# Half-width GEMMs: the high-weight products with both parts of the split activation issued as one matmul

A Trainium2 kernel in Tile, reviewed for correctness before it was run.

## The reference

~~~python
import jax, jax.numpy as jnp
from jax import lax
import numpy as np
D_MODEL = 1024
BATCH = 1
SEQ = 512
DEPTH = 2
D_FF = 2816
LRU_WIDTH = 1024
LRU_HEADS = 4
LRU_HEAD_DIM = LRU_WIDTH // LRU_HEADS
LRU_CONV = 4
LRU_PAD = (2, 1)
LRU_C = 8.0
SC_WIDTH = 512
SC_CONV = 3
SC_PAD = (1, 1)
SGU_WIDTH = 512
SGU_HEADS = 4
SGU_HEAD_DIM = SGU_WIDTH // SGU_HEADS
CHUNK = 128
N_BRANCH = 3
EPS = 1e-6
_PART = (LRU_WIDTH, LRU_WIDTH, SC_WIDTH, SC_WIDTH, SC_WIDTH,
         SGU_WIDTH, SGU_WIDTH, N_BRANCH * D_MODEL)
D_IN = sum(_PART)
SPLIT_POINTS = tuple(int(p) for p in np.cumsum(_PART)[:-1])
kernel_name = "hybrid_rglru_shortconv_sgu_encoder"
def rmsnorm(x, g):
    xf = x.astype(jnp.float32)
    y = xf * lax.rsqrt(jnp.mean(xf * xf, axis=-1, keepdims=True) + EPS)
    return y.astype(x.dtype) * g
def layernorm(x, g, b):
    xf = x.astype(jnp.float32)
    mu = jnp.mean(xf, axis=-1, keepdims=True)
    var = jnp.mean(jnp.square(xf - mu), axis=-1, keepdims=True)
    return ((xf - mu) * lax.rsqrt(var + EPS)).astype(x.dtype) * g + b
def swiglu(h, w_gate, w_up, w_down):
    return (jax.nn.silu(h @ w_gate) * (h @ w_up)) @ w_down
def depthwise_conv(x, w, pad):
    c = x.shape[-1]
    return lax.conv_general_dilated(
        x, w[:, None, :], window_strides=(1,), padding=[pad],
        dimension_numbers=("NWC", "WIO", "NWC"), feature_group_count=c)
def _lin_combine(left, right):
    a_l, b_l = left
    a_r, b_r = right
    return a_l * a_r, a_r * b_l + b_r
def rg_lru(x, w_a, b_a, w_x, b_x, lam, reverse):
    bsz, s, wdt = x.shape
    xh = x.reshape(bsz, s, LRU_HEADS, LRU_HEAD_DIM)
    r = jax.nn.sigmoid(jnp.einsum("bshd,hde->bshe", xh, w_a).reshape(bsz, s, wdt) + b_a)
    i = jax.nn.sigmoid(jnp.einsum("bshd,hde->bshe", xh, w_x).reshape(bsz, s, wdt) + b_x)
    log_a = (-LRU_C * jax.nn.softplus(-lam.astype(jnp.float32))) * r.astype(jnp.float32)
    a = jnp.exp(log_a)
    u = (i * x).astype(jnp.float32) * jnp.sqrt(-jnp.expm1(2.0 * log_a))
    _, h = lax.associative_scan(_lin_combine, (a, u), reverse=reverse, axis=1)
    return h.astype(x.dtype)
def spatial_gating(u, v, ln_g, ln_b, w_s, b_s):
    u = jax.nn.gelu(u)
    v = layernorm(jax.nn.gelu(v), ln_g, ln_b)
    bsz, s, _ = v.shape
    vc = v.reshape(bsz, s // CHUNK, CHUNK, SGU_HEADS, SGU_HEAD_DIM)
    mixed = jnp.einsum("gpq,bnqgc->bnpgc", w_s, vc) + b_s.T[:, :, None]
    return u * mixed.reshape(bsz, s, SGU_WIDTH)
def mixer_block(h, w_in, lru_conv_w, lru_conv_b, lru_wa, lru_ba, lru_wx, lru_bx,
                lru_lambda, lru_w_out, sc_conv_w, sc_w_out, sgu_ln_g, sgu_ln_b,
                sgu_w_s, sgu_b, sgu_w_out, w_o):
    z = h @ w_in
    lru_gate, lru_x, sc_b, sc_c, sc_x, sgu_u, sgu_v, merge = jnp.split(z, SPLIT_POINTS, axis=-1)
    xc = depthwise_conv(lru_x, lru_conv_w, LRU_PAD) + lru_conv_b
    h_fwd = rg_lru(xc, lru_wa[0], lru_ba[0], lru_wx[0], lru_bx[0], lru_lambda[0], reverse=False)
    h_bwd = rg_lru(xc, lru_wa[1], lru_ba[1], lru_wx[1], lru_bx[1], lru_lambda[1], reverse=True)
    y_a = ((h_fwd + h_bwd) * jax.nn.gelu(lru_gate)) @ lru_w_out
    y_b = (sc_b * depthwise_conv(sc_c * sc_x, sc_conv_w, SC_PAD)) @ sc_w_out
    y_c = spatial_gating(sgu_u, sgu_v, sgu_ln_g, sgu_ln_b, sgu_w_s, sgu_b) @ sgu_w_out
    g = jax.nn.sigmoid(merge).reshape(*merge.shape[:-1], N_BRANCH, D_MODEL)
    m = g[..., 0, :] * y_a + g[..., 1, :] * y_b + g[..., 2, :] * y_c
    return m @ w_o
def setup_inputs(seed: int = 0) -> dict:
    key = jax.random.key(seed)
    ks = iter(jax.random.split(key, 32))
    L, D, F = DEPTH, D_MODEL, D_FF
    def w(shape, fan_in):
        return jax.random.normal(next(ks), shape, jnp.float32) * (fan_in ** -0.5)
    def gain(shape):
        return 1.0 + 0.02 * jax.random.normal(next(ks), shape, jnp.float32)
    def bias(shape):
        return 0.02 * jax.random.normal(next(ks), shape, jnp.float32)
    a0 = jax.random.uniform(next(ks), (L, 2, LRU_WIDTH), jnp.float32, 0.9, 0.999)
    s0 = a0 ** (1.0 / LRU_C)
    lru_lambda = jnp.log(s0) - jnp.log1p(-s0)
    return {
        "x": jax.random.normal(next(ks), (BATCH, SEQ, D), jnp.float32),
        "ffn1_pre_g": gain((L, D)),
        "ffn1_w_gate": w((L, D, F), D),
        "ffn1_w_up": w((L, D, F), D),
        "ffn1_w_down": w((L, F, D), F),
        "ffn1_post_g": gain((L, D)),
        "mix_pre_g": gain((L, D)),
        "w_in": w((L, D, D_IN), D),
        "lru_conv_w": w((L, LRU_CONV, LRU_WIDTH), LRU_CONV),
        "lru_conv_b": bias((L, LRU_WIDTH)),
        "lru_wa": w((L, 2, LRU_HEADS, LRU_HEAD_DIM, LRU_HEAD_DIM), LRU_HEAD_DIM),
        "lru_ba": bias((L, 2, LRU_WIDTH)),
        "lru_wx": w((L, 2, LRU_HEADS, LRU_HEAD_DIM, LRU_HEAD_DIM), LRU_HEAD_DIM),
        "lru_bx": bias((L, 2, LRU_WIDTH)),
        "lru_lambda": lru_lambda,
        "lru_w_out": w((L, LRU_WIDTH, D), LRU_WIDTH),
        "sc_conv_w": w((L, SC_CONV, SC_WIDTH), SC_CONV),
        "sc_w_out": w((L, SC_WIDTH, D), SC_WIDTH),
        "sgu_ln_g": gain((L, SGU_WIDTH)),
        "sgu_ln_b": bias((L, SGU_WIDTH)),
        "sgu_w_s": w((L, SGU_HEADS, CHUNK, CHUNK), CHUNK),
        "sgu_b": bias((L, SGU_HEADS, CHUNK)),
        "sgu_w_out": w((L, SGU_WIDTH, D), SGU_WIDTH),
        "w_o": w((L, D, D), D),
        "mix_post_g": gain((L, D)),
        "ffn2_pre_g": gain((L, D)),
        "ffn2_w_gate": w((L, D, F), D),
        "ffn2_w_up": w((L, D, F), D),
        "ffn2_w_down": w((L, F, D), F),
        "ffn2_post_g": gain((L, D)),
    }
def reference(x, ffn1_pre_g, ffn1_w_gate, ffn1_w_up, ffn1_w_down, ffn1_post_g,
              mix_pre_g, w_in, lru_conv_w, lru_conv_b, lru_wa, lru_ba, lru_wx, lru_bx,
              lru_lambda, lru_w_out, sc_conv_w, sc_w_out, sgu_ln_g, sgu_ln_b,
              sgu_w_s, sgu_b, sgu_w_out, w_o, mix_post_g,
              ffn2_pre_g, ffn2_w_gate, ffn2_w_up, ffn2_w_down, ffn2_post_g):
    for l in range(DEPTH):
        f1 = swiglu(rmsnorm(x, ffn1_pre_g[l]), ffn1_w_gate[l], ffn1_w_up[l], ffn1_w_down[l])
        x = x + 0.5 * rmsnorm(f1, ffn1_post_g[l])
        mx = mixer_block(rmsnorm(x, mix_pre_g[l]), w_in[l], lru_conv_w[l], lru_conv_b[l],
                         lru_wa[l], lru_ba[l], lru_wx[l], lru_bx[l], lru_lambda[l],
                         lru_w_out[l], sc_conv_w[l], sc_w_out[l], sgu_ln_g[l], sgu_ln_b[l],
                         sgu_w_s[l], sgu_b[l], sgu_w_out[l], w_o[l])
        x = x + rmsnorm(mx, mix_post_g[l])
        f2 = swiglu(rmsnorm(x, ffn2_pre_g[l]), ffn2_w_gate[l], ffn2_w_up[l], ffn2_w_down[l])
        x = x + 0.5 * rmsnorm(f2, ffn2_post_g[l])
    return x
_first_inputs = setup_inputs
def setup_inputs(seed=0):
    import zlib
    import numpy as np
    out = dict(_first_inputs(seed))
    spreads = {}
    factors = {'ffn1_post_g': 2.987,
     'lru_ba': 64.0,
     'lru_bx': 57.195,
     'sgu_ln_g': 18.926,
     'sgu_ln_b': 17.671,
     'sgu_b': 17.719,
     'ffn2_pre_g': 3.929,
     'ffn2_post_g': 5.98,
     'mix_post_g': 3.2}
    for name, (base, spread) in spreads.items():
        noise = np.random.default_rng([zlib.crc32(name.encode()), seed]).standard_normal(out[name].shape)
        drawn = base * np.exp(spread * noise) if base else spread * noise
        out[name] = __import__('jax').numpy.asarray(drawn.astype(out[name].dtype))
    for name, factor in factors.items():
        out[name] = (out[name] * factor).astype(out[name].dtype)
    return out
_narrow_inputs = setup_inputs
def setup_inputs(seed=0):
    out = dict(_narrow_inputs(seed))
    wider = {'lru_conv_b': 4.11, 'lru_wa': 3.13, 'lru_ba': 3.51, 'lru_lambda': 3.05, 'ffn2_post_g': 3.3}
    for name, times in wider.items():
        mean = out[name].mean()
        out[name] = (mean + times * (out[name] - mean)).astype(out[name].dtype)
    return out
_drawn_inputs = setup_inputs
def setup_inputs(seed=0):
    import zlib
    import numpy as np
    out = dict(_drawn_inputs(seed))
    spreads = {}
    factors = {}
    for name, (base, spread) in spreads.items():
        noise = np.random.default_rng([zlib.crc32(name.encode()), seed]).standard_normal(out[name].shape)
        drawn = base * np.exp(spread * noise) if base else spread * noise
        out[name] = __import__('jax').numpy.asarray(drawn.astype(out[name].dtype))
    for name, factor in factors.items():
        out[name] = (out[name] * factor).astype(out[name].dtype)
    return out
~~~

## The kernel before

This version passed the check below.

~~~python
from contextlib import ExitStack
import numpy as np
import concourse.bass as bass
import concourse.tile as tile
from concourse import mybir
from concourse._compat import with_exitstack
F32 = mybir.dt.float32
F32R = mybir.dt.float32r
AF = mybir.ActivationFunctionType
ALU = mybir.AluOpType
PSUM = bass.MemoryType.PSUM
L = 2
ROOTS = "natural_log_exp_and_others"
P = 128
S = 512
D = 1024
KD = D // P
FF = 2816
HS = 256
GROUPS = (7, 7, 8)
SKEW = 3
AHEAD = 4
LEAD = 3
EPS = 1e-6
HALVES = (slice(0, HS), slice(HS, S))
FULL = slice(0, S)
O_GATE, O_LX, O_SB, O_SC, O_SX, O_U, O_V, O_M = 0, 1024, 2048, 2560, 3072, 3584, 4096, 4608
C_F1PRE, C_F1POST, C_MPRE, C_MPOST, C_F2PRE, C_F2POST = 0, 8, 16, 24, 32, 40
C_CW, C_CB, C_BA, C_BX, C_LAM, C_SCW = 48, 80, 88, 104, 120, 136
NC = 148
def plan():
    units = []
    for l in range(L):
        for f in (1, 2):
            if f == 2:
                units += [(("in", l, O_LX + 128 * c), 1024) for c in range(8)]
                units += [(("v", l, j), 1024) for j in range(4)]
                for t in range(4):
                    units += [(("in", l, o + 128 * t), 1024) for o in (O_SC, O_SX, O_SB)]
                units += [(("in", l, O_U + 128 * g), 1024) for g in range(4)]
                for i in range(4):
                    units.append((("br", "sc_w_out", l, 2 * i), 1024))
                    units += [(("in", l, O_M + 1024 + 128 * (2 * i + j)), 1024) for j in range(2)]
                for h in range(4):
                    units += [(("rg", l, h, d), 1024) for d in range(2)]
                    units += [(("in", l, O_GATE + 128 * (2 * h + j)), 1024) for j in range(2)]
                    units.append((("br", "sgu_w_out", l, 2 * h), 1024))
                    units += [(("in", l, O_M + 2048 + 128 * (2 * h + j)), 1024) for j in range(2)]
                for d in range(8):
                    units.append((("in", l, O_M + 128 * d), 1024))
                    units.append((("sq", "lru_w_out", l, d), 1024))
                units += [(("sq", "w_o", l, d), 1024) for d in range(8)]
            m0 = 0
            for g in GROUPS:
                for m in range(m0, m0 + g):
                    units += [((w, f, l, m), 1024) for w in ("gate", "up")]
                units += [(("down", f, l, m0, g, d), g * 128) for d in range(8)]
                m0 += g
    return units
def unit_array(key, a):
    kind = key[0]
    if kind == "in":
        _, l, c = key
        w = a["w_in"][l][:, c:c + 128]
    elif kind in ("gate", "up"):
        _, f, l, m = key
        w = a[f"ffn{f}_w_{kind}"][l][:, 128 * m:128 * m + 128]
    elif kind == "sq":
        _, n, l, d = key
        w = a[n][l][:, 128 * d:128 * d + 128]
    elif kind == "down":
        _, f, l, m0, g, d = key
        w = a[f"ffn{f}_w_down"][l][128 * m0:128 * (m0 + g), 128 * d:128 * d + 128]
    elif kind == "v":
        _, l, j = key
        w = a["w_in"][l][256 * j:256 * j + 256, O_V:O_V + 512]
    elif kind == "br":
        _, n, l, d = key
        w = a[n][l][:, 128 * d:128 * d + 256].reshape(4, P, 2, 128)
        return w.transpose(1, 2, 0, 3)
    elif kind == "rg":
        _, l, h, d = key
        w = np.stack([a["lru_wa"][l, d, h], a["lru_wx"][l, d, h]]).reshape(2, 2, P, 256)
        return w.transpose(2, 0, 1, 3)
    return w.reshape(-1, P, w.shape[-1]).transpose(1, 0, 2)
def per_channel(v):
    return v.reshape(-1, P).T
def layouts(a):
    units = plan()
    flat = np.empty(sum(n for _, n in units) * P, np.float32)
    o = 0
    for key, n in units:
        flat[o:o + P * n].reshape(P, n)[:] = unit_array(key, a).reshape(P, n)
        o += P * n
    cst = np.empty((P, L * NC), np.float32)
    for l in range(L):
        parts = [a[n][l] for n in ("ffn1_pre_g", "ffn1_post_g", "mix_pre_g", "mix_post_g", "ffn2_pre_g", "ffn2_post_g")]
        parts += [a["lru_conv_w"][l], a["lru_conv_b"][l], a["lru_ba"][l], a["lru_bx"][l], a["lru_lambda"][l], a["sc_conv_w"][l]]
        cst[:, l * NC:(l + 1) * NC] = np.concatenate([per_channel(v) for v in parts], axis=1)
    rows = np.stack([np.stack([a["sgu_ln_g"][l], a["sgu_ln_b"][l], a["sgu_b"][l].reshape(-1)]) for l in range(L)])
    ws = np.ascontiguousarray(a["sgu_w_s"].transpose(3, 0, 1, 2)).reshape(P, L * 512)
    xt = a["x"][0].T.reshape(KD, P, S).transpose(1, 0, 2)
    return {
        "xt": np.ascontiguousarray(xt), "cst": cst, "rows": rows.reshape(1, -1).copy(), "ws": ws, "wp": flat,
    }
class Weights:
    def __init__(self, nc, wp, raw_p, slot_p, ahead):
        self.nc, self.wp, self.raw_p, self.slot_p = nc, wp, raw_p, slot_p
        self.units = plan()
        self.loaded, self.n, self.used, self.off, self.ahead = 0, 0, 0, 0, ahead
        self.raw = []
        self.ready = {}
    def load(self):
        n = self.units[self.loaded][1]
        raw = self.raw_p.tile([P, 1024], F32, tag="raw", name="raw")[:, :n]
        self.nc.sync.dma_start(out=raw, in_=self.wp[self.off:self.off + P * n].rearrange("(p n) -> p n", p=P))
        self.raw.append(raw)
        self.loaded += 1
        self.off += P * n
    def prep(self):
        if not self.raw:
            self.load()
        raw, n = self.raw.pop(0), self.units[self.n][1]
        w = self.slot_p.tile([P, 2, 1024], F32R, tag="slot", name="w")
        hi, lo = w[:, 0, :n], w[:, 1, :n]
        high = self.nc.scalar.activation(out=hi, in_=raw, func=AF.Copy)
        low = self.nc.vector.tensor_tensor(out=lo, in0=raw, in1=hi.bitcast(F32), op=ALU.subtract)
        self.ready[self.n] = w
        self.n += 1
        return high, low
    def take(self, key):
        assert self.units[self.used][0] == key, (self.units[self.used], key)
        while self.n < len(self.units) and self.n <= self.used + self.ahead:
            self.prep()
        self.used += 1
        return self.ready.pop(self.used - 1)
@with_exitstack
def trunk(ctx: ExitStack, tc: tile.TileContext, xt: bass.AP, cst: bass.AP, rows: bass.AP, ws: bass.AP, wp: bass.AP, out: bass.AP):
    nc = tc.nc
    const = ctx.enter_context(tc.tile_pool(name="const", bufs=1))
    slot_p = ctx.enter_context(tc.tile_pool(name="slots", bufs=21))
    raw_p = ctx.enter_context(tc.tile_pool(name="raws", bufs=3))
    tmp = ctx.enter_context(tc.tile_pool(name="tmp", bufs=12))
    row_p = ctx.enter_context(tc.tile_pool(name="rowp", bufs=1))
    ps_p = ctx.enter_context(tc.tile_pool(name="psp", bufs=7, space=PSUM))
    st_p = ctx.enter_context(tc.tile_pool(name="stp", bufs=1, space=PSUM))
    def t2(name, dt=F32):
        return tmp.tile([P, S], dt, tag="t2", name=name)
    def bank(name="ps"):
        return ps_p.tile([P, S], F32, tag="ps", name=name)
    def pairs(name, n):
        tiles = []
        def at(k, part, ts=FULL):
            while len(tiles) <= k // 2:
                tiles.append(slot_p.tile([P, 2, 2, S], F32R, tag="slot", name=name))
            return tiles[k // 2][:, k % 2, part, ts]
        return at
    wt = Weights(nc, wp, raw_p, slot_p, ahead=AHEAD)
    x = [slot_p.tile([P, 4, S], F32, tag="slot", name="x") for _ in range(2)]
    c = const.tile([P, L * NC], F32, name="c")
    nc.sync.dma_start(out=c, in_=cst)
    for ts in HALVES:
        for k in range(0, KD, 2):
            nc.sync.dma_start(out=x[k // 4][:, k % 4:k % 4 + 2, ts], in_=xt[:, k:k + 2, ts])
            if ts is HALVES[0] and k in (2, 6):
                wt.load()
    nc.scalar.preload_act_table_set(ROOTS)
    ones = const.tile([P, P], F32, name="ones")
    nc.vector.memset(ones, 1.0 / D)
    def col(l, j):
        return c[:, l * NC + j:l * NC + j + 1]
    def after(a, b):
        tc.add_manual_dep(a.ins, b.ins.name, mybir.DependencyInfo(mybir.DependencyClass.NoSync, mybir.DependencyReason.DATA), reason="table set")
    def halved():
        for l in range(L):
            for j in (C_F1POST, C_F2POST):
                v = c[:, l * NC + j:l * NC + j + 8]
                nc.vector.tensor_scalar(out=v, in0=v, scalar1=0.5, scalar2=None, op0=ALU.mult)
    def derived(last):
        n = 16
        lam = const.tile([P, L, n], F32, name="lam")
        for l in range(L):
            v = nc.vector.tensor_copy(out=lam[:, l], in_=c[:, l * NC + C_LAM:l * NC + C_LAM + n])
            after(v, last)
        neg, s, w, w2, q = (const.tile([P, L, n], F32, name=f"d{i}") for i in range(5))
        nc.scalar.activation(out=s, in_=lam, func=AF.Abs)
        nc.scalar.activation(out=s, in_=s, func=AF.Sigmoid, scale=-1.0)
        nc.vector.tensor_scalar(out=neg, in0=lam, scalar1=-1.0, scalar2=0.0, op0=ALU.mult, op1=ALU.max)
        nc.vector.tensor_scalar(out=w, in0=s, scalar1=-1.0, scalar2=2.0, op0=ALU.mult, op1=ALU.add)
        nc.vector.reciprocal(out=w, in_=w)
        nc.vector.tensor_tensor(out=w, in0=w, in1=s, op=ALU.mult)
        nc.vector.tensor_tensor(out=w2, in0=w, in1=w, op=ALU.mult)
        terms = 9
        nc.vector.memset(q, 1.0 / (2 * terms - 1))
        for i in range(terms - 2, -1, -1):
            nc.vector.tensor_tensor(out=q, in0=q, in1=w2, op=ALU.mult)
            nc.vector.tensor_scalar(out=q, in0=q, scalar1=1.0 / (2 * i + 1), scalar2=None, op0=ALU.add)
        nc.vector.tensor_tensor(out=q, in0=q, in1=w, op=ALU.mult)
        nc.vector.scalar_tensor_tensor(out=q, in0=q, scalar=2.0, in1=neg, op0=ALU.mult, op1=ALU.add)
        pos = const.tile([P, L, n], F32, name="cpos")
        ngt = const.tile([P, L, n], F32, name="cneg")
        nc.vector.tensor_scalar(out=pos, in0=q, scalar1=8.0, scalar2=None, op0=ALU.mult)
        nc.vector.tensor_scalar(out=ngt, in0=q, scalar1=-8.0, scalar2=None, op0=ALU.mult)
        return pos, ngt
    later = []
    def mm3(ps, w_hi, w_lo, a_hi, a_lo, first, last):
        nc.tensor.matmul(out=ps, lhsT=w_hi, rhs=a_hi, start=first, stop=False)
        nc.tensor.matmul(out=ps, lhsT=w_hi, rhs=a_lo, start=False, stop=False)
        mm = nc.tensor.matmul(out=ps, lhsT=w_lo, rhs=a_hi, start=False, stop=last)
        for wait in list(later):
            wait[0] -= 1
            if wait[0] <= 0:
                if wait[0] == 0:
                    after(wait[1], mm)
                later.remove(wait)
    def gemm(ps, w, a, n, ts=FULL, base=0, ks=None):
        for k in ks or range(n):
            o = base + 128 * k
            mm3(ps, w[:, 0, o:o + 128], w[:, 1, o:o + 128], a(k, 0, ts), a(k, 1, ts), k == 0, k == n - 1)
    def split(dst, k, src, ts=FULL):
        nc.scalar.activation(out=dst(k, 0, ts), in_=src, func=AF.Copy)
        nc.vector.tensor_tensor(out=dst(k, 1, ts), in0=src, in1=dst(k, 0, ts).bitcast(F32), op=ALU.subtract)
    def roots(anchor):
        load = nc.scalar.preload_act_table_set(ROOTS)
        after(load, anchor)
        return load
    def rstd(acc, r, load, steps):
        ps = st_p.tile([P, S], F32, tag="st", name="st")[:, :HS]
        mm = nc.tensor.matmul(out=ps, lhsT=ones, rhs=acc, start=True, stop=True)
        later.append([steps, mm])
        t = t2("rt")
        r0, sq = t[:, :HS], t[:, HS:]
        ln = nc.scalar.activation(out=r0, in_=ps, func=AF.Ln)
        if load is not None:
            after(ln, load)
        nc.scalar.activation(out=r0, in_=r0, func=AF.Exp, scale=-0.5)
        square = nc.scalar.activation(out=sq, in_=r0, func=AF.Square)
        nc.vector.scalar_tensor_tensor(out=sq, in0=sq, scalar=-0.5, in1=ps, op0=ALU.mult, op1=ALU.mult)
        nc.vector.scalar_tensor_tensor(out=r, in0=sq, scalar=1.5, in1=r0, op0=ALU.add, op1=ALU.mult)
        return square
    E8 = EPS * D / P
    PAIRS = [(k // 4, slice(k % 4, k % 4 + 2)) for k in range(0, KD, 2)]
    def bc(v):
        return v[:, None, :].to_broadcast([P, 2, HS])
    def post(fa, acc, ts, load, store):
        r = t2("r1")[:, :HS]
        rstd(acc[:, ts], r, load, 0 if store else 4 if ts is HALVES[0] else 9)
        for n, (i, js) in enumerate(PAIRS):
            f, xi = fa[i][:, js, ts], x[i][:, js, ts]
            nc.vector.tensor_tensor(out=f, in0=f, in1=bc(r), op=ALU.mult)
            nc.vector.tensor_tensor(out=xi, in0=xi, in1=f, op=ALU.add)
            if store:
                nc.sync.dma_start(out=out[:, 2 * n:2 * n + 2, ts], in_=xi)
    def cut(n, l, g, xn, ts, y):
        for k in (2 * n, 2 * n + 1):
            yk, gk = y[:, k % 2], col(l, g + k)
            nc.scalar.activation(out=xn(k, 0, ts), in_=yk, func=AF.Copy, scale=gk)
            nc.vector.scalar_tensor_tensor(out=xn(k, 1, ts), in0=yk, scalar=gk, in1=xn(k, 0, ts).bitcast(F32), op0=ALU.mult, op1=ALU.subtract)
    def scale(ts, scratch, r, steps, load=False):
        tot = scratch[0][:, 0:2, ts]
        for n, (i, js) in enumerate(PAIRS):
            sq = scratch[i][:, js, ts]
            last = nc.scalar.activation(out=sq, in_=x[i][:, js, ts], func=AF.Square)
            if n:
                nc.vector.tensor_tensor(out=tot, in0=tot, in1=sq, op=ALU.add)
        nc.vector.scalar_tensor_tensor(out=tot[:, 0], in0=tot[:, 0], scalar=E8, in1=tot[:, 1], op0=ALU.add, op1=ALU.add)
        return rstd(tot[:, 0], r, roots(last) if load else None, steps)
    def pre(l, g, xn, ts, scratch):
        r = t2("r2")[:, :HS]
        scale(ts, scratch, r, 36)
        for n, (i, js) in enumerate(PAIRS):
            y = scratch[i][:, js, ts]
            nc.vector.tensor_tensor(out=y, in0=x[i][:, js, ts], in1=bc(r), op=ALU.mult)
            cut(n, l, g, xn, ts, y)
    def ffn(l, f, xn, rn, fa, end, first):
        gp = C_F1POST if f == 1 else C_F2POST
        acc = t2("acc")
        m0 = 0
        def hidden(m, h, wg, wu, ts, n, first=None):
            pg, pu = bank("pg"), bank("pu")
            gemm(pg[:, :n], wg, xn, KD, ts)
            gemm(pu[:, :n], wu, xn, KD, ts)
            before = first and first()
            sg = t2("sg")
            nc.vector.tensor_tensor(out=sg[:, :n], in0=rn[:, ts], in1=pg[:, :n], op=ALU.mult)
            silu = nc.scalar.activation(out=sg[:, :n], in_=sg[:, :n], func=AF.Silu)
            if before:
                after(silu, before)
            nc.vector.tensor_tensor(out=sg[:, :n], in0=sg[:, :n], in1=pu[:, :n], op=ALU.mult)
            nc.vector.tensor_tensor(out=sg[:, :n], in0=sg[:, :n], in1=rn[:, ts], op=ALU.mult)
            split(h, m, sg[:, :n], ts)
        for gi, g in enumerate(GROUPS):
            h = pairs("h", g)
            skew = SKEW if gi == 0 else 0
            ws_ = []
            for m in range(skew):
                ws_.append((wt.take(("gate", f, l, m0 + m)), wt.take(("up", f, l, m0 + m))))
                hidden(m, h, *ws_[m], HALVES[0], HS, first if m == 0 else None)
            for m in range(skew):
                hidden(m, h, *ws_[m], HALVES[1], HS)
            for m in range(skew, g):
                hidden(m, h, wt.take(("gate", f, l, m0 + m)), wt.take(("up", f, l, m0 + m)), FULL, S)
            last = gi == len(GROUPS) - 1
            if not last:
                for d in range(8):
                    w = wt.take(("down", f, l, m0, g, d))
                    ps = bank("pd")
                    gemm(ps, w, h, g)
                    dst = fa[d // 4][:, d % 4, :]
                    if gi == 0:
                        nc.scalar.activation(out=dst, in_=ps, func=AF.Copy)
                    else:
                        add = nc.vector.tensor_tensor(out=dst, in0=dst, in1=ps, op=ALU.add)
                        if not decay:
                            decay.extend(derived(add))
            else:
                out_halves(l, gp, g, h, ("down", f, l, m0, g), fa, acc, True, end)
            m0 += g
    def out_halves(l, gp, g, h, key, fa, acc, add, end):
        ws_ = []
        for s, ts in enumerate(HALVES):
            early = []
            if s == 0:
                for d in range(LEAD):
                    ws_.append(wt.take(key + (d,)))
                    early.append(bank("po")[:, :HS])
                    gemm(early[d], ws_[d], h, g, ts, ks=range(g - 1))
                for d in range(LEAD):
                    gemm(early[d], ws_[d], h, g, ts, ks=[g - 1])
            for d in range(8):
                if d < len(early):
                    ps = early[d]
                else:
                    if s == 0:
                        ws_.append(wt.take(key + (d,)))
                    ps = bank("po")[:, :HS]
                    gemm(ps, ws_[d], h, g, ts)
                dst = fa[d // 4][:, d % 4, ts]
                sq = acc[:, ts] if d == 0 else t2("sq")[:, :HS]
                if add:
                    nc.vector.tensor_tensor(out=dst, in0=dst, in1=ps, op=ALU.add)
                    nc.scalar.activation(out=sq, in_=dst, func=AF.Square)
                    cp = nc.scalar.activation(out=dst, in_=dst, func=AF.Copy, scale=col(l, gp + d))
                else:
                    nc.scalar.activation(out=sq, in_=ps, func=AF.Square)
                    cp = nc.scalar.activation(out=dst, in_=ps, func=AF.Copy, scale=col(l, gp + d))
                if s == 0 and d == 5:
                    load = roots(cp)
                if d == 1:
                    nc.vector.scalar_tensor_tensor(out=acc[:, ts], in0=acc[:, ts], scalar=E8, in1=sq, op0=ALU.add, op1=ALU.add)
                elif d > 1:
                    nc.vector.tensor_tensor(out=acc[:, ts], in0=acc[:, ts], in1=sq, op=ALU.add)
            end(s, acc, load if s == 0 else None)
    def mixer(l, xn, fa, end):
        rw = slot_p.tile([P, 4, 512], F32, tag="slot", name="rw")
        for i in range(3):
            o = (3 * l + i) * 512
            nc.sync.dma_start(out=rw[:, i], in_=rows[0:1, o:o + 512].to_broadcast([P, 512]))
        nc.sync.dma_start(out=rw[:, 3], in_=ws[:, 512 * l:512 * l + 512])
        lng, lnb, wsT = rw[:, 0], rw[:, 1], rw[:, 3]
        xraw = [slot_p.tile([P, 4, S], F32, tag="slot", name="xraw") for _ in range(2)]
        ws_ = []
        for s, ts in enumerate(HALVES):
            for ct in range(8):
                if s == 0:
                    ws_.append(wt.take(("in", l, O_LX + 128 * ct)))
                ps = bank("px")[:, :HS]
                gemm(ps, ws_[ct], xn, KD, ts)
                nc.scalar.activation(out=xraw[ct // 4][:, ct % 4, ts], in_=ps, func=AF.Copy)
        vn = slot_p.tile([P, 4, S], F32, tag="slot", name="vn")
        pv = [bank("pv") for _ in range(4)]
        for j in range(4):
            w = wt.take(("v", l, j))
            for n in range(4):
                tn = slice(128 * n, 128 * n + 128)
                for k in range(2):
                    kk = 2 * j + k
                    wk = slice(512 * k, 512 * k + 512)
                    first, last = kk == 0, kk == KD - 1
                    nc.tensor.matmul(out=pv[n], lhsT=xn(kk, 0, tn), rhs=w[:, 0, wk], start=first, stop=False)
                    nc.tensor.matmul(out=pv[n], lhsT=xn(kk, 0, tn), rhs=w[:, 1, wk], start=False, stop=False)
                    nc.tensor.matmul(out=pv[n], lhsT=xn(kk, 1, tn), rhs=w[:, 0, wk], start=False, stop=last)
        st = row_p.tile([P, 4, 6], F32, name="st")
        ag = row_p.tile([P, 4, 2], F32, name="ag")
        sd = row_p.tile([P, 4, 3], F32, name="sd")
        for n in range(4):
            nc.scalar.activation(out=vn[:, n], in_=pv[n], func=AF.Gelu_apprx_tanh)
            nc.vector.bn_stats(out=st[:, n], in_=vn[:, n])
            nc.vector.bn_aggr(out=ag[:, n], in_=st[:, n])
        var, s0, s1, s2 = ag[:, :, 1], sd[:, :, 0], sd[:, :, 1], sd[:, :, 2]
        nc.vector.tensor_scalar(out=s2, in0=var, scalar1=EPS, scalar2=None, op0=ALU.add)
        nc.scalar.activation(out=s0, in_=s2, func=AF.Sqrt)
        nc.vector.reciprocal(out=s0, in_=s0)
        nc.vector.tensor_tensor(out=s1, in0=s0, in1=s0, op=ALU.mult)
        nc.vector.scalar_tensor_tensor(out=s1, in0=s1, scalar=-0.5, in1=s2, op0=ALU.mult, op1=ALU.mult)
        nc.vector.scalar_tensor_tensor(out=s0, in0=s1, scalar=1.5, in1=s0, op0=ALU.add, op1=ALU.mult)
        for n in range(4):
            v = vn[:, n]
            nc.vector.tensor_scalar(out=v, in0=v, scalar1=ag[:, n, 0:1], scalar2=sd[:, n, 0:1], op0=ALU.subtract, op1=ALU.mult)
            nc.vector.tensor_tensor(out=v, in0=v, in1=lng, op=ALU.mult)
            nc.vector.tensor_tensor(out=v, in0=v, in1=lnb, op=ALU.add)
        xc = pairs("xc", 8)
        def conv(ct):
            src, dst = xraw[ct // 4][:, ct % 4, :], t2("conv")
            def w(k):
                return col(l, C_CW + 8 * k + ct)
            nc.vector.tensor_scalar(out=dst, in0=src, scalar1=w(2), scalar2=col(l, C_CB + ct), op0=ALU.mult, op1=ALU.add)
            for k, to, of in ((0, slice(2, S), slice(0, S - 2)), (1, slice(1, S), slice(0, S - 1)), (3, slice(0, S - 1), slice(1, S))):
                nc.vector.scalar_tensor_tensor(out=dst[:, to], in0=src[:, of], scalar=w(k), in1=dst[:, to], op0=ALU.mult, op1=ALU.add)
            split(xc, ct, dst)
        yb = pairs("yb", 4)
        for t in range(4):
            pc, px, pb = bank("pc"), bank("px"), bank("pb")
            gemm(pc, wt.take(("in", l, O_SC + 128 * t)), xn, KD)
            prod = t2("prod")
            nc.scalar.activation(out=prod, in_=pc, func=AF.Copy)
            gemm(px, wt.take(("in", l, O_SX + 128 * t)), xn, KD)
            conv(2 * t)
            nc.vector.tensor_tensor(out=prod, in0=prod, in1=px, op=ALU.mult)
            gemm(pb, wt.take(("in", l, O_SB + 128 * t)), xn, KD)
            conv(2 * t + 1)
            y = t2("ysc")
            def w(k):
                return col(l, C_SCW + 4 * k + t)
            nc.vector.tensor_scalar(out=y, in0=prod, scalar1=w(1), scalar2=None, op0=ALU.mult)
            nc.vector.scalar_tensor_tensor(out=y[:, 1:], in0=prod[:, :S - 1], scalar=w(0), in1=y[:, 1:], op0=ALU.mult, op1=ALU.add)
            nc.vector.scalar_tensor_tensor(out=y[:, :S - 1], in0=prod[:, 1:], scalar=w(2), in1=y[:, :S - 1], op0=ALU.mult, op1=ALU.add)
            nc.vector.tensor_tensor(out=y, in0=y, in1=pb, op=ALU.mult)
            split(yb, t, y)
        yc = pairs("yc", 4)
        for g in range(4):
            gs = slice(128 * g, 128 * g + 128)
            pu = bank("psu")
            gemm(pu, wt.take(("in", l, O_U + 128 * g)), xn, KD)
            u = t2("us")
            nc.scalar.activation(out=u, in_=pu, func=AF.Gelu_apprx_tanh)
            pm = bank("pm")
            for n in range(4):
                nc.tensor.matmul(out=pm[:, 128 * n:128 * n + 128], lhsT=vn[:, n, gs], rhs=wsT[:, gs], start=True, stop=True)
            mx = t2("mx")
            nc.vector.tensor_tensor(out=mx.rearrange("p (n q) -> p n q", n=4), in0=pm.rearrange("p (n q) -> p n q", n=4), in1=rw[:, 2:3, gs].to_broadcast([P, 4, 128]), op=ALU.add)
            nc.vector.tensor_tensor(out=mx, in0=mx, in1=u, op=ALU.mult)
            split(yc, g, mx)
        part = [slot_p.tile([P, 4, S], F32, tag="slot", name="part") for _ in range(2)]
        table = []
        def look(**k):
            op = nc.scalar.activation(**k)
            if table:
                after(op, table[-1])
            table.append(op)
        def merge(b, y, wn, d2):
            w = wt.take(("br", wn, l, d2))
            for d in (d2, d2 + 1):
                py = bank("py")
                gemm(py, w, y, 4, base=512 * (d - d2))
                pg = bank("pmg")
                gemm(pg, wt.take(("in", l, O_M + 1024 * b + 128 * d)), xn, KD)
                dst = part[d // 4][:, d % 4, :]
                sg = t2("sgm")
                look(out=sg, in_=pg, func=AF.Sigmoid)
                if b == 1:
                    nc.vector.tensor_tensor(out=dst, in0=sg, in1=py, op=ALU.mult)
                else:
                    nc.vector.tensor_tensor(out=sg, in0=sg, in1=py, op=ALU.mult)
                    nc.vector.tensor_tensor(out=dst, in0=dst, in1=sg, op=ALU.add)
        for d2 in range(0, 8, 2):
            merge(1, yb, "sc_w_out", d2)
        ya = pairs("ya", 8)
        both = [(d, j) for d in range(2) for j in range(2)]
        for h in range(4):
            r4, i4, t4 = (slot_p.tile([P, 4, S], F32, tag="slot", name=n) for n in ("r4", "i4", "t4"))
            xf = []
            for j in range(2):
                xf.append(t2("xf"))
                nc.vector.tensor_tensor(out=xf[j], in0=xc(2 * h + j, 0).bitcast(F32), in1=xc(2 * h + j, 1).bitcast(F32), op=ALU.add)
            for d in range(2):
                w = wt.take(("rg", l, h, d))
                for dst, bias, a in ((r4, C_BA, 0), (i4, C_BX, 1)):
                    for j in range(2):
                        cb = 8 * d + 2 * h + j
                        ps = bank("prg")
                        for k in range(2):
                            o = 512 * a + 256 * k + 128 * j
                            mm3(ps, w[:, 0, o:o + 128], w[:, 1, o:o + 128], xc(2 * h + k, 0), xc(2 * h + k, 1), k == 0, k == 1)
                        v = dst[:, 2 * d + j]
                        look(out=v, in_=ps, func=AF.Sigmoid, bias=col(l, bias + cb))
                        if a == 1:
                            nc.vector.tensor_tensor(out=v, in0=v, in1=xf[j], op=ALU.mult)
            pg = []
            for j in range(2):
                pg.append(bank("plg"))
                gemm(pg[j], wt.take(("in", l, O_GATE + 128 * (2 * h + j))), xn, KD)
            def decays(d, j, m):
                cb = 8 * d + 2 * h + j
                return decay[m][:, l, cb:cb + 1]
            for i, (d, j) in enumerate(both):
                look(out=t4[:, i], in_=r4[:, i], func=AF.Tanh, scale=decays(d, j, 0))
            for i, (d, j) in enumerate(both):
                look(out=r4[:, i], in_=r4[:, i], func=AF.Exp, scale=decays(d, j, 1))
                a2 = t2("a2")
                nc.vector.tensor_tensor(out=a2, in0=r4[:, i], in1=r4[:, i], op=ALU.mult)
                nc.vector.scalar_tensor_tensor(out=t4[:, i], in0=a2, scalar=1.0, in1=t4[:, i], op0=ALU.add, op1=ALU.mult)
            for i, (d, j) in enumerate(both):
                look(out=t4[:, i], in_=t4[:, i], func=AF.Sqrt)
                nc.vector.tensor_tensor(out=i4[:, i], in0=i4[:, i], in1=t4[:, i], op=ALU.mult)
                q = slice(None) if d == 0 else slice(None, None, -1)
                nc.vector.tensor_tensor_scan(out=t4[:, i][:, q], data0=r4[:, i][:, q], data1=i4[:, i][:, q], initial=0.0, op0=ALU.mult, op1=ALU.add)
            for j in range(2):
                gg = t2("gg")
                look(out=gg, in_=pg[j], func=AF.Gelu_apprx_tanh)
                nc.vector.tensor_tensor(out=t4[:, j], in0=t4[:, j], in1=t4[:, 2 + j], op=ALU.add)
                nc.vector.tensor_tensor(out=gg, in0=gg, in1=t4[:, j], op=ALU.mult)
                split(ya, 2 * h + j, gg)
            merge(2, yc, "sgu_w_out", 2 * h)
        mg = pairs("mg", 8)
        for d in range(8):
            pg, py = bank("pmg"), bank("py")
            gemm(pg, wt.take(("in", l, O_M + 128 * d)), xn, KD)
            sg = t2("sgm")
            look(out=sg, in_=pg, func=AF.Sigmoid)
            gemm(py, wt.take(("sq", "lru_w_out", l, d)), ya, KD)
            nc.vector.tensor_tensor(out=sg, in0=sg, in1=py, op=ALU.mult)
            nc.vector.tensor_tensor(out=sg, in0=sg, in1=part[d // 4][:, d % 4, :], op=ALU.add)
            split(mg, d, sg)
        acc = t2("acc")
        out_halves(l, C_MPOST, KD, mg, ("sq", "w_o", l), fa, acc, False, end)
    stages = [(l, s) for l in range(L) for s in range(3)]
    gains = (C_F1PRE, C_MPRE, C_F2PRE)
    def new_slots(name):
        return [slot_p.tile([P, 4, S], F32, tag="slot", name=name) for _ in range(2)]
    xn, rn = pairs("xn", 8), t2("rn")
    scratch = new_slots("scr")
    def cuts(l, g, xn, ts):
        for n, (i, js) in enumerate(PAIRS):
            cut(n, l, g, xn, ts, x[i][:, js, ts])
    for n, (i, js) in enumerate(PAIRS):
        cut(n, 0, gains[0], xn, HALVES[0], x[i][:, js, HALVES[0]])
        if n % 2:
            wt.prep()
    scale(HALVES[0], scratch, rn[:, HALVES[0]], 0)
    def rest():
        cuts(0, gains[0], xn, HALVES[1])
        root = scale(HALVES[1], scratch, rn[:, HALVES[1]], 0)
        halved()
        return root
    decay = []
    def chain(ts, acc, load, nxt, fa, box):
        post(fa, acc, ts, load, nxt is None)
        if nxt is not None:
            l, g = nxt[0], gains[nxt[1]]
            if "xn" not in box:
                box["xn"] = pairs("xn", 8)
                box["rn"] = t2("rn") if nxt[1] != 1 else None
            if nxt[1] == 1:
                pre(l, g, box["xn"], ts, fa)
            else:
                cuts(l, g, box["xn"], ts)
                scale(ts, fa, box["rn"][:, ts], 50)
    for i, (l, s) in enumerate(stages):
        fa = new_slots("fa")
        nxt = stages[i + 1] if i + 1 < len(stages) else None
        box = {}
        def end(half, acc, load, nxt=nxt, fa=fa, box=box):
            ts = HALVES[half]
            chain(ts, acc, load, nxt, fa, box)
        if s == 1:
            mixer(l, xn, fa, end)
        else:
            ffn(l, 1 if s == 0 else 2, xn, rn, fa, end, rest if i == 0 else None)
        xn, rn = box.get("xn"), box.get("rn")
def kernel(**inputs):
    import concourse.bacc as bacc
    from concourse.bass_utils import run_bass_kernel_spmd as run
    a = {k: np.asarray(v) for k, v in inputs.items()}
    arrays = layouts(a)
    nc = bacc.Bacc("TRN2", target_bir_lowering=False, num_devices=1)
    args = {n: nc.dram_tensor(n, v.shape, F32, kind="ExternalInput").ap() for n, v in arrays.items()}
    out = nc.dram_tensor("out", (P, KD, S), F32, kind="ExternalOutput").ap()
    with tile.TileContext(nc) as tc:
        trunk(tc, out=out, **args)
    r = run(nc, [arrays], core_ids=[0])
    o = r.results[0]["out"]
    return np.ascontiguousarray(o.transpose(2, 1, 0).reshape(1, S, D))
~~~

## The change

Each GEMM uses three float32r products per contraction tile: high weight with high activation, high weight with low activation, and low weight with high activation. For the half-sequence GEMMs the first two share a stationary operand and each stream only 256 columns. The change streams both activation parts as one 512-column moving operand into a PSUM output whose middle dimension has step zero, so both parts accumulate onto the same 256 columns. The first contraction tile keeps the three-instruction form because it opens the accumulation group, and the bookkeeping that places the statistics matmuls moves into `tick`.

~~~diff
--- before.py
+++ after.py
@@ -205,9 +205,10 @@
     later = []
     def mm3(ps, w_hi, w_lo, a_hi, a_lo, first, last):
         nc.tensor.matmul(out=ps, lhsT=w_hi, rhs=a_hi, start=first, stop=False)
         nc.tensor.matmul(out=ps, lhsT=w_hi, rhs=a_lo, start=False, stop=False)
-        mm = nc.tensor.matmul(out=ps, lhsT=w_lo, rhs=a_hi, start=False, stop=last)
+        tick(nc.tensor.matmul(out=ps, lhsT=w_lo, rhs=a_hi, start=False, stop=last))
+    def tick(mm):
         for wait in list(later):
             wait[0] -= 1
             if wait[0] <= 0:
                 if wait[0] == 0:
@@ -215,8 +216,13 @@
                 later.remove(wait)
     def gemm(ps, w, a, n, ts=FULL, base=0, ks=None):
         for k in ks or range(n):
             o = base + 128 * k
+            if ts is not FULL and k > 0:
+                both = ps[:, None, :].to_broadcast([P, 2, HS])
+                nc.tensor.matmul(out=both, lhsT=w[:, 0, o:o + 128], rhs=a(k, slice(0, 2), ts), start=False, stop=False)
+                tick(nc.tensor.matmul(out=ps, lhsT=w[:, 1, o:o + 128], rhs=a(k, 0, ts), start=False, stop=k == n - 1))
+                continue
             mm3(ps, w[:, 0, o:o + 128], w[:, 1, o:o + 128], a(k, 0, ts), a(k, 1, ts), k == 0, k == n - 1)
     def split(dst, k, src, ts=FULL):
         nc.scalar.activation(out=dst(k, 0, ts), in_=src, func=AF.Copy)
         nc.vector.tensor_tensor(out=dst(k, 1, ts), in0=src, in1=dst(k, 0, ts).bitcast(F32), op=ALU.subtract)
~~~

## The check

The check is the build for the chip, then a run in the instruction-level simulator with its race detector on. The run must end, and the outputs must be finite and agree with the reference within bounds. The ways it can end:

A. it passes
B. a data race: two accesses to the same memory (SBUF, PSUM or DRAM) that nothing orders, a PSUM bank conflict among them
C. a semaphore race: a wait that different increments can meet, or an increment or clear that is not ordered with a wait and can change what the wait sees
D. deadlock or hang: instructions wait on each other for ever, whether the build finds the cycle, the simulator stops, or the run times out
E. NaN or inf turns up in an output or on the way
F. wrong values: finite, but they differ from the reference by more than the check allows
G. a read of memory that was never written or still holds another tile's data, or an access out of bounds
H. the build refuses the kernel: no space, an operand or instruction that the hardware rules do not allow, or a check of the builder such as low-precision accumulation
I. the chip stops the program with an error

## The review, before the run

**Repeated PSUM output (greatest risk).** `both = ps[:, None, :].to_broadcast([P, 2, HS])` has a middle step of 0. Output columns j and 256+j of one matmul therefore name the same fp32 word.
- The result is right only if the second visit adds to what the first visit left.
- By the Trainium skill's "PSUM — Partial Sum Buffer" page, a matmul without `first_mm` decides element by element: it adds where the bit is set and overwrites where it is clear. "TensorE: Matmul & The Clock Gate" describes moving columns streaming one per cycle, so the two visits are 256 columns apart.
- On that model the word receives old + w_hi·a_hi + w_hi·a_lo, which is what is wanted.
- No page states what happens when one matmul names a word twice. A simulator that gathers the old bank, adds the whole product and stores it back would keep only the second visit. It would lose w_hi·a_hi for every k > 0, leaving seven of eight main terms missing in a K=8 GEMM. That result is finite and grossly wrong.
- A builder rule against a zero step on an output would refuse the kernel instead.

**Opening the group.** `start=True` with a repeated output would overwrite twice, and `if ts is not FULL and k > 0` avoids this. At k = 0, `mm3` issues its first product with `start=first`, which sets the bits on exactly the 256 columns used later. Every folded matmul has `start=False` and lands on set bits.
- In `out_halves` the early call `ks=range(g - 1)` includes k = 0. The follow-up `ks=[g - 1]` continues the same bank, with no other group in it.
- `stop=k == n - 1` sits on the last product, as before.

**Shapes.** `a(k, slice(0, 2), ts)` indexes `tiles[k // 2][:, k % 2, part, ts]`, giving [128, 2, 256] with steps 512 and 1. The order is hi, then lo. The output is [128, 2, 256] and the stationary operand [128, 128]. There are 512 moving columns, exactly the limit, and the output touches 1 KiB of one bank.
- - The contiguous run is 256 and the stationary and moving operands stay F32R.
- All half-width callers pass `pairs` accessors (`xn`, `h`, `mg`), so a slice for `part` is legal.
- `ps` is always 256 wide there: `pg[:, :n]` with n = HS, or `bank(...)[:, :HS]`.

**Which calls change.** `ts is not FULL` is an identity test. The default argument and the explicit `FULL` in `hidden` are the same object. The full-width, `v`, recurrent-gate and SGU matmuls are untouched.

**Uninitialised reads.** The folded matmul reads both parts of the half, and `cut` or `split` writes both for that `ts`. The old code read the same bytes in two instructions, so the dependencies cover the same data.

**Ordering.** The writer is TensorE alone until evacuation. ScalarE and VectorE readers depend on the whole bank through Tile, and the zero-step pattern stays within the tile's 256 columns. Bank count (7 + 1) and slot use are unchanged. No explicit semaphores are added.

**Bookkeeping.** `tick` runs once per k in both forms, with the `w_lo` product as anchor. The counts 4, 9, 36 and 50 still mean the same positions in traced order, so no new dependency cycle appears. `tick` is defined before any call reaches it.

**Numerics.** For each k the addition order is hi·hi, hi·lo, lo·hi, as before. If the repeat accumulates, the sums match the passing version.

The least trusted place is the matmul into `both`. Everything else closes. The k = 0 exception shows that the overwrite rule was taken into account, and the element-wise accumulation rule supports the fold. That leaves passing the likeliest outcome, without certainty.

Chances: A 0.51, B 0.02, C 0.01, D 0.01, E 0.01, F 0.27, G 0.02, H 0.14, I 0.01.

Forecast: A

## The result

The version was refused by the build.

~~~text
AssertionError: Matmult output 0 (pg_163): the access pattern [[512, 128], [0, 2], [1, 256]] ([step, count] pairs, steps in elements) names some elements more than once. No semaphore wait can go between two writes of one instruction, and bass does not define which of them stays (an accumulating DMA loses additions). Name each element once, or split the instruction into several, each waiting for the one before to complete.
  line 575, in trunk: ffn(l, 1 if s == 0 else 2, xn, rn, fa, end, rest if i == 0 else None)
  line 304, in ffn: hidden(m, h, *ws_[m], HALVES[0], HS, first if m == 0 else None)
  line 287, in hidden: gemm(pg[:, :n], wg, xn, KD, ts)
  line 222, in gemm: nc.tensor.matmul(out=both, lhsT=w[:, 0, o:o + 128], rhs=a(k, slice(0, 2), ts), start=False, stop=False)
~~~

## The repair

A later version passed the same check. Against the failing version:

~~~diff
--- before.py
+++ after.py
@@ -206,8 +206,8 @@
     def mm3(ps, w_hi, w_lo, a_hi, a_lo, first, last):
         nc.tensor.matmul(out=ps, lhsT=w_hi, rhs=a_hi, start=first, stop=False)
         nc.tensor.matmul(out=ps, lhsT=w_hi, rhs=a_lo, start=False, stop=False)
-        tick(nc.tensor.matmul(out=ps, lhsT=w_lo, rhs=a_hi, start=False, stop=last))
-    def tick(mm):
+        behind(nc.tensor.matmul(out=ps, lhsT=w_lo, rhs=a_hi, start=False, stop=last))
+    def behind(mm):
         for wait in list(later):
             wait[0] -= 1
             if wait[0] <= 0:
@@ -217,12 +217,15 @@
     def gemm(ps, w, a, n, ts=FULL, base=0, ks=None):
         for k in ks or range(n):
             o = base + 128 * k
-            if ts is not FULL and k > 0:
-                both = ps[:, None, :].to_broadcast([P, 2, HS])
-                nc.tensor.matmul(out=both, lhsT=w[:, 0, o:o + 128], rhs=a(k, slice(0, 2), ts), start=False, stop=False)
-                tick(nc.tensor.matmul(out=ps, lhsT=w[:, 1, o:o + 128], rhs=a(k, 0, ts), start=False, stop=k == n - 1))
-                continue
             mm3(ps, w[:, 0, o:o + 128], w[:, 1, o:o + 128], a(k, 0, ts), a(k, 1, ts), k == 0, k == n - 1)
+    def halfgemm(ps, w, a, n, ts, ks=None):
+        for k in ks or range(n):
+            o = 128 * k
+            nc.tensor.matmul(out=ps.rearrange("p (a t) -> p a t", a=2), lhsT=w[:, 0, o:o + 128], rhs=a(k, slice(0, 2), ts), start=k == 0, stop=False)
+            behind(nc.tensor.matmul(out=ps[:, :HS], lhsT=w[:, 1, o:o + 128], rhs=a(k, 0, ts), start=False, stop=k == n - 1))
+    def fold(dst, ps):
+        nc.scalar.activation(out=dst, in_=ps[:, HS:], func=AF.Copy)
+        nc.vector.tensor_tensor(out=dst, in0=dst, in1=ps[:, :HS], op=ALU.add)
     def split(dst, k, src, ts=FULL):
         nc.scalar.activation(out=dst(k, 0, ts), in_=src, func=AF.Copy)
         nc.vector.tensor_tensor(out=dst(k, 1, ts), in0=src, in1=dst(k, 0, ts).bitcast(F32), op=ALU.subtract)
@@ -284,15 +287,22 @@
         m0 = 0
         def hidden(m, h, wg, wu, ts, n, first=None):
             pg, pu = bank("pg"), bank("pu")
-            gemm(pg[:, :n], wg, xn, KD, ts)
-            gemm(pu[:, :n], wu, xn, KD, ts)
+            if n == S:
+                gemm(pg, wg, xn, KD, ts)
+                gemm(pu, wu, xn, KD, ts)
+            else:
+                both = t2("both")
+                for w, a, b in ((wg, pg, both[:, :HS]), (wu, pu, both[:, HS:])):
+                    halfgemm(a, w, xn, KD, ts)
+                    fold(b, a)
+                pg, pu = both[:, :HS], both[:, HS:]
             before = first and first()
             sg = t2("sg")
-            nc.vector.tensor_tensor(out=sg[:, :n], in0=rn[:, ts], in1=pg[:, :n], op=ALU.mult)
+            nc.vector.tensor_tensor(out=sg[:, :n], in0=rn[:, ts], in1=pg, op=ALU.mult)
             silu = nc.scalar.activation(out=sg[:, :n], in_=sg[:, :n], func=AF.Silu)
             if before:
                 after(silu, before)
-            nc.vector.tensor_tensor(out=sg[:, :n], in0=sg[:, :n], in1=pu[:, :n], op=ALU.mult)
+            nc.vector.tensor_tensor(out=sg[:, :n], in0=sg[:, :n], in1=pu, op=ALU.mult)
             nc.vector.tensor_tensor(out=sg[:, :n], in0=sg[:, :n], in1=rn[:, ts], op=ALU.mult)
             split(h, m, sg[:, :n], ts)
         for gi, g in enumerate(GROUPS):
@@ -329,27 +339,27 @@
             if s == 0:
                 for d in range(LEAD):
                     ws_.append(wt.take(key + (d,)))
-                    early.append(bank("po")[:, :HS])
-                    gemm(early[d], ws_[d], h, g, ts, ks=range(g - 1))
+                    early.append(bank("po"))
+                    halfgemm(early[d], ws_[d], h, g, ts, ks=range(g - 1))
                 for d in range(LEAD):
-                    gemm(early[d], ws_[d], h, g, ts, ks=[g - 1])
+                    halfgemm(early[d], ws_[d], h, g, ts, ks=[g - 1])
             for d in range(8):
                 if d < len(early):
                     ps = early[d]
                 else:
                     if s == 0:
                         ws_.append(wt.take(key + (d,)))
-                    ps = bank("po")[:, :HS]
-                    gemm(ps, ws_[d], h, g, ts)
+                    ps = bank("po")
+                    halfgemm(ps, ws_[d], h, g, ts)
                 dst = fa[d // 4][:, d % 4, ts]
                 sq = acc[:, ts] if d == 0 else t2("sq")[:, :HS]
                 if add:
-                    nc.vector.tensor_tensor(out=dst, in0=dst, in1=ps, op=ALU.add)
-                    nc.scalar.activation(out=sq, in_=dst, func=AF.Square)
-                    cp = nc.scalar.activation(out=dst, in_=dst, func=AF.Copy, scale=col(l, gp + d))
+                    nc.vector.tensor_tensor(out=dst, in0=dst, in1=ps[:, HS:], op=ALU.add)
+                    nc.vector.tensor_tensor(out=dst, in0=dst, in1=ps[:, :HS], op=ALU.add)
                 else:
-                    nc.scalar.activation(out=sq, in_=ps, func=AF.Square)
-                    cp = nc.scalar.activation(out=dst, in_=ps, func=AF.Copy, scale=col(l, gp + d))
+                    fold(dst, ps)
+                nc.scalar.activation(out=sq, in_=dst, func=AF.Square)
+                cp = nc.scalar.activation(out=dst, in_=dst, func=AF.Copy, scale=col(l, gp + d))
                 if s == 0 and d == 5:
                     load = roots(cp)
                 if d == 1:
@@ -370,9 +380,9 @@
             for ct in range(8):
                 if s == 0:
                     ws_.append(wt.take(("in", l, O_LX + 128 * ct)))
-                ps = bank("px")[:, :HS]
-                gemm(ps, ws_[ct], xn, KD, ts)
-                nc.scalar.activation(out=xraw[ct // 4][:, ct % 4, ts], in_=ps, func=AF.Copy)
+                ps = bank("px")
+                halfgemm(ps, ws_[ct], xn, KD, ts)
+                fold(xraw[ct // 4][:, ct % 4, ts], ps)
         vn = slot_p.tile([P, 4, S], F32, tag="slot", name="vn")
         pv = [bank("pv") for _ in range(4)]
         for j in range(4):
~~~

## Which parts matter

Each of these was run through the same check:

- the repair without its part at lines 287 to 295 (from `gemm(pg[:, :n], wg, xn, KD, ts)`) of the failing version: passed the check
- the repair without its part at lines 332 to 335 (from `early.append(bank("po")[:, :HS])`) of the failing version: was refused by the build ("AssertionError: tensor_tensor free size mismatch: AP[0] has 256 elements per partition, AP[2] has 0 elements per partition /   line 596, in kernel: trunk(tc, out=out, **args) /   line 585, in trunk: ffn(l, 1 if s == 0 else 2, xn, rn, fa, end, rest if i == 0 else None)")
- the repair without its part at lines 342 to 343 (from `ps = bank("po")[:, :HS]`) of the failing version: was refused by the build ("AssertionError: tensor_tensor free size mismatch: AP[0] has 256 elements per partition, AP[2] has 0 elements per partition /   line 596, in kernel: trunk(tc, out=out, **args) /   line 585, in trunk: ffn(l, 1 if s == 0 else 2, xn, rn, fa, end, rest if i == 0 else None)")
- the repair without its part at lines 347 to 375 (from `nc.vector.tensor_tensor(out=dst, in0=dst, in1=ps, op=ALU.add)`) of the failing version: was refused by the build ("AssertionError: tensor_tensor free size mismatch: AP[0] has 256 elements per partition, AP[2] has 512 elements per partition /   line 596, in kernel: trunk(tc, out=out, **args) /   line 585, in trunk: ffn(l, 1 if s == 0 else 2, xn, rn, fa, end, rest if i == 0 else None)")

## Why

**The fault.** One line in `gemm` builds the refused operand: `both = ps[:, None, :].to_broadcast([P, 2, HS])`. The next line passes it as the destination: `nc.tensor.matmul(out=both, ...)`. The middle dimension has count 2 and step 0, so each partition lists 2 × 256 = 512 output positions over only 256 distinct words. Every word is named twice.

**How the message arises.** The printed pattern `[[512, 128], [0, 2], [1, 256]]` matches this term by term. It shows 128 partitions stepping one 512-element row, then the repeat, then 256 contiguous columns. The builder raises inside the matmul call, before anything is simulated.

The frames lead from `ffn` to `hidden(m, h, wg, wu, ts...)` with `HALVES[0]`, and then to `gemm(pg[:, :n], wg, xn, KD, ts)`. This is the first half-width GEMM traced: stage 0, group 0, m = 0. Its k = 0 trip takes `mm3`, because the branch asks for `k > 0`. The k = 1 trip is the first to build `both`. Any later half-width GEMM with more than one contraction tile builds the same pattern.

The message cites the output pattern alone. `start=False` and the bits set at k = 0 did not exempt the instruction.

**What removes it.** The repair deletes the five-line branch from `gemm`, so no output has a zero step. The saving comes back in `halfgemm`, whose output is `ps.rearrange("p (a t) -> p a t", a=2)` over a whole bank. Its 512 columns are distinct: the a_hi product lands in columns 0 to 255 and the a_lo product in 256 to 511.

With distinct columns, `start=k == 0` can open the group across the full width, so the k = 0 exception goes. The w_lo product accumulates into `ps[:, :HS]`. The two halves are then added after the matmuls, by `fold` or, in the `add` branch of `out_halves`, by two adds, each VectorE add taking one input from PSUM. This is a cure: the same three products reach the sum, each through an output that names every element once.

**What the part runs decide.**
- Without the change at lines 287 to 295 the kernel passed. `hidden` then calls the repaired `gemm`, which is plain `mm3`. Converting `hidden` to `halfgemm` and `fold` is therefore not needed for the check.
- Without lines 332 to 335, or without 342 to 343, a bank stays sliced to `[:, :HS]`. The reader's `ps[:, HS:]` is then empty, which gives "AP[2] has 0 elements per partition".
- Without lines 347 to 375, the old add reads a whole bank as `in1=ps`: 512 elements against 256.

Those three refusals are size mismatches, not the original message. They show that in `out_halves` the reader must match the bank slice and GEMM call that it follows; no run separated the allocation from the GEMM call. They do not show that each part removes the fault. Renaming `tick` to `behind` is neutral.

**Smallest repair.** Deleting only the `if ts is not FULL and k > 0:` block leaves the three-instruction form for every k, which is what the version that passed issued. That edit alone was not run.

**Not settled.** No run shows what the simulator would have computed for the doubled output. The `px` lines of `mixer` fall inside the 347 to 375 part and were not run separately.

## On a chip

Nothing shown settles whether this does harm on a chip. The Trainium skill's "PSUM — Partial Sum Buffer" page says that a matmul without `first_mm` adds where the bit is set, which would favour a correct sum, but it measures no output that names a word twice in one instruction. What is shown is the builder's objection, whose message says that bass does not define which of the two writes stays.

## The review in hindsight

The review named the cause but chose another letter. It picked out the matmul into `both` as the least trusted place and wrote "A builder rule against a zero step on an output would refuse the kernel instead", yet gave H 0.14 against A 0.51.

The step that went wrong is "The k = 0 exception shows that the overwrite rule was taken into account, and the element-wise accumulation rule supports the fold. That leaves passing the likeliest outcome". It let plausible accumulation in the hardware count as if it made acceptance by the builder likely. Care in the code about overwriting says nothing about whether the operand is legal. The review had written earlier that no page states what one matmul does when it names a word twice, so the suspicion was still open when it forecast a pass.

The code offered a sign. Every other `to_broadcast` in the kernel is on a source: `in1=bc(r)`, the `rw[:, 2:3, gs]` operand, and `in_=rows[0:1, o:o + 512]`. The version that passed gave no precedent for a broadcast destination. The "DMA: Bandwidth & Descriptors" page also tells authors to name each destination element once in a DMA while allowing a source to repeat. That rule concerns DMAs, but it should have raised the chance of a similar builder rule here.

The shape and bookkeeping checks agree with the code and the printed pattern. The ordering check was not put to the test, since the build stopped first.

## What to carry to other kernels

When a change puts a broadcast, a zero step or overlapping rows on an operand, check whether that operand is a source or a destination. The builder refuses a matmul output whose pattern names an element twice, even with `start=False` on an accumulating bank. To stream two moving parts against one stationary operand in one matmul, give each its own columns and add them afterwards, and change the allocation, the matmul and every reader together. Check that no VectorE add takes both halves from PSUM, because the chip reads a second PSUM tensor input as zeros without an error; `fold` copies one half to SBUF first. A plausible account of the hardware's accumulation is not evidence that the builder accepts the operand.
